# A change to a kernel

A Trainium2 kernel in Tile. Each change is traced through the code before it is run; then its result is given, and at the end why.

## The inputs

From the reference program:

~~~python
D_MODEL = 1024
BATCH = 1
SEQ = 128
DEPTH = 2
DEC_BATCH = 1
DEC_SEQ = 256
PAST_LEN = 128
GRID_W = 64
HA = 4
DK_A = 64
DV_A = 64
WA = HA * DK_A
HB = 4
DQK_B = 32
DV_B = 64
WB = HB * 2 * DQK_B
HC = 4
DK_C = 64
DV_C = 64
WC = HC * DK_C
HD = 4
DK_D = 64
DV_D = 64
WD = HD * DK_D
N_BRANCH = 4
BRANCH_W = 256
FFN_DIM = 2816
SHORT_CONV = 3
CHUNK = 64
Q_BLOCK = 128
ROPE_BASE = 10000.0
EPS = 1e-6
N_MOD = 9
IN_SIZES = (WA, WA, WA, WA, 2 * HA, 2 * HA,
            WB, WB, HB * DV_B,
            WC, WC, WC, WC, 2 * HC, 2 * HC,
            WD, WD, WD, WD,
            N_BRANCH * D_MODEL)
N_IN = sum(IN_SIZES)
kernel_name = 'hybrid_diffusion_trunk_step'
~~~

The reference program's inputs, by name, type and shape:

~~~text
x_prompt: float32 [1, 128, 1024]
x_sample: float32 [1, 256, 1024]
cache_diff_k: float32 [1, 2, 4, 128, 64]
cache_diff_v: float32 [1, 2, 4, 128, 64]
state_delta: float32 [1, 2, 2, 4, 64, 64]
state_mlstm_C: float32 [1, 2, 2, 4, 64, 64]
state_mlstm_n: float32 [1, 2, 2, 4, 64]
state_mlstm_m: float32 [1, 2, 2, 4]
state_ret: float32 [1, 2, 2, 4, 64, 64]
c: float32 [1, 1024]
c_ctx: float32 [1024]
w_ada: float32 [2, 1024, 9216]
b_ada: float32 [2, 9216]
norm_g: float32 [2, 3, 1024]
ffn_w_gate: float32 [2, 2, 1024, 2816]
ffn_w_up: float32 [2, 2, 1024, 2816]
ffn_w_down: float32 [2, 2, 2816, 1024]
w_in: float32 [2, 1024, 7968]
dn_conv_w: float32 [2, 3, 768]
dn_a_log: float32 [2, 2, 4]
dn_dt_bias: float32 [2, 2, 4]
dn_norm_g: float32 [2, 64]
da_qn_g: float32 [2, 32]
da_kn_g: float32 [2, 32]
da_lambda: float32 [2, 4, 32]
da_norm_g: float32 [2, 64]
ml_i_bias: float32 [2, 2, 4]
ml_f_bias: float32 [2, 2, 4]
ml_norm_g: float32 [2, 64]
ret_decay_logit: float32 [2, 2, 4]
ret_norm_g: float32 [2, 64]
w_branch: float32 [2, 4, 256, 1024]
w_out: float32 [2, 1024, 1024]
~~~

## The kernel

This version passes the check below. Parts that the changes do not touch are left out, as marked.

~~~python
import math
from contextlib import ExitStack, contextmanager
import concourse.bass as bass
import concourse.tile as tile
from concourse import mybir
F32 = mybir.dt.float32
F32R = mybir.dt.float32r
I32 = mybir.dt.int32
AF = mybir.ActivationFunctionType
ALU = mybir.AluOpType
AX = mybir.AxisListType.X
PSUM = bass.MemoryType.PSUM
DRAM = bass.MemoryType.DRAM
D = 1024
T = 384
# ... lines 16 to 25 left out
C_CI, C_CF = 2832, 2840
C_DQ, C_DK, C_DV, C_DG = 2848, 3104, 3360, 3616
C_MERGE = 3872
K_ID, K_UF, K_UB, K_LF, K_LB, K_REL, K_PF, K_PB, K_SEL = [128 * i for i in range(9)]
# ... lines 30 to 36 stand in the diff
    i = np.arange(128)
    c = np.zeros((128, NCONST), np.float32)
    c[:, K_ID:K_ID + 128] = np.eye(128)
    c[:, K_UF:K_UF + 128] = i[:, None] <= i[None, :]
# ... lines 41 to 43 left out
    c[:, K_REL:K_REL + 128] = np.abs(i[:, None] - i[None, :])
# ... lines 45 to 51 left out
    f32 = np.float32
    t = np.arange(256)
    freqs = (f32(10000.0) ** (-np.arange(8, dtype=f32) / f32(8))).astype(f32)
    ar = ((t // 64).astype(f32)[:, None] * freqs).astype(f32)
# ... lines 56 to 66 stand in the diff
        self.temps = temps
    def tmp(self, shape, name):
        k = 1 if math.prod(shape[1:]) <= 256 else 2
        return self.temps.tile(shape, F32, tag=f"t{k}", name=name, bufs=(0, NT1, NT2)[k])
    def tile(self, shape, dt, tag=None, name=None, bufs=None):
        return self.r.tile(shape, dt, name=name)
class Trunk:
    def __init__(self, tc, ins, outs, cst, rope):
        self.tc, self.nc = tc, tc.nc
        self.I, self.O = ins, outs
        self.cst_ap, self.rope_ap = cst, rope
        self.es = ExitStack()
    def pool(self, name, bufs=1, space=None, **kw):
        if space is None:
            return self.tc.tile_pool(name=name, bufs=bufs, reuse_waits="tile", **kw)
        return self.tc.tile_pool(name=name, bufs=bufs, space=space, **kw)
    def open_base(self):
        e = self.es.enter_context
        self.const = e(self.pool("const"))
        self.wp = e(self.pool("wp"))
        self.small = e(self.pool("small", bufs=2))
        self.pm = e(self.pool("pm", bufs=4, space=PSUM))
        self.px = e(self.pool("px", bufs=4, space=PSUM))
        self.ring = Ring(e(self.pool("ring")), RING, e(self.pool("temps")))
        self.bp = e(self.pool("bp"))
        self.gp = e(self.pool("gp"))
        self.dr = e(self.tc.tile_pool(name="dr", bufs=2, space=DRAM))
    def k(self, off, n=128):
        return self.cst[:, off:off + n]
    def mmps(self, n=T, name="mm"):
        return self.pm.tile([128, n], F32, tag="mm", name=name)
    def mxps(self, shape, name="mx"):
        return self.px.tile(shape, F32, tag="mx", name=name)
# ... lines 100 to 103 left out
        nc.vector.tensor_scalar(v, src, scale, eps, op0=ALU.mult, op1=ALU.add)
        nc.vector.tensor_scalar(out.bitcast(I32), v.bitcast(I32), -0.5, 1597463007.0, op0=ALU.mult, op1=ALU.add)
        for _ in range(3):
# ... lines 107 to 111 left out
        hi = self.wp.tile(shape, F32R, tag="whi", name="whi", bufs=3)
# ... lines 113 to 117 left out
        raw = self.wp.tile(shape, F32, tag="raw", name="raw", bufs=3)
# ... lines 119 to 124 left out
        nc.tensor.matmul(ps, w[0], x[0], start=start, stop=False)
        nc.tensor.matmul(ps, w[0], x[1], start=False, stop=False)
        nc.tensor.matmul(ps, w[1], x[0], start=False, stop=stop)
    def block(self, ps, w, x, nk=KD):
        for k in range(nk):
            self.mm3(ps, (w[0][:, k], w[1][:, k]), (x[0][:, k], x[1][:, k]), k == 0, k == nk - 1)
    def setup(self):
        nc, I = self.nc, self.I
# ... lines 133 to 139 left out
        if True:
# ... lines 141 to 166 left out
            for b in range(3):
                xr = ip.tile([128, D], F32, tag="xr", name="xr", bufs=2)
                nc.sync.dma_start(xr, I["x_prompt"][0] if b == 0 else I["x_sample"][0, 128 * (b - 1):128 * b])
                for hf in range(2):
                    tp = self.mxps([128, 4, 128])
                    for kk in range(4):
                        c0 = (hf * 4 + kk) * 128
                        nc.tensor.transpose(tp[:, kk], xr[:, c0:c0 + 128], self.k(K_ID))
                    nc.vector.tensor_copy(self.xT[:, 4 * hf:4 * hf + 4, 128 * b:128 * b + 128], tp)
    def ada_rows(self, l, mod, p):
        nc = self.nc
        cond = self.cond.rearrange("p (s k) -> p k s", s=2)
        row = p.tile([2, D], F32, tag="mrow", name="mrow", bufs=2)
        for hf in range(2):
            ps = self.pm.tile([2, 512], F32, tag="mm", name="arow")
            for j in range(2):
                raw = self.wcols(self.I["w_ada"][l], mod * D + 512 * hf + 256 * j)
                for kk in range(KD):
                    nc.tensor.matmul(ps[:, 256 * j:256 * j + 256], cond[:, kk], raw[:, kk],
                                     start=(kk == 0 and j == 0), stop=(kk == KD - 1 and j == 1))
            nc.scalar.copy(row[:, 512 * hf:512 * hf + 512], ps)
        tp = self.mxps([128, 8, 2])
        for kk in range(KD):
            nc.tensor.transpose(tp[:, kk], row[:, 128 * kk:128 * kk + 128], self.k(K_ID)[0:2, 0:2])
        b = self.prm[l][:, R_B + 8 * mod:R_B + 8 * mod + 8]
        nc.vector.tensor_tensor(self.mods[l][:, :, 8 * mod:8 * mod + 8].rearrange("p s k -> p k s"), tp,
                                b.unsqueeze(2).to_broadcast([128, 8, 2]), op=ALU.add)
    def ada(self, l, mod):
        nc = self.nc
# ... lines 196 to 212 stand in the diff
                )
            yield
        ps = self.mxps([128, 2, 8])
        for r in range(4):
# ... lines 217 to 221 left out
        nc.vector.tensor_tensor(self.mods[l][:, :, 8 * mod:8 * mod + 8], ps, b.unsqueeze(1).to_broadcast([128, 2, 8]),
                                op=ALU.add)
        yield
    def ada_jobs(self, l, mods):
        for m in mods:
            yield from self.ada(l, m)
    def sq_begin(self):
        self.sqacc = self.wp.tile([128, T], F32, tag="sqacc", name="sqacc", bufs=1)
        self.sqn = 0
    def sq_add(self, kk):
        nc = self.nc
# ... lines 233 to 239 stand in the diff
    def norm(self, l, n):
        nc = self.nc
        m, prm = self.mods[l], self.prm[l]
        gs = self.small.tile([128, 2, 8], F32, tag="gs", name="gs")
# ... lines 244 to 248 left out
        ps = self.mxps([128, 3])
# ... lines 250 to 252 left out
        r = self.small.tile([128, 3], F32, tag="nr", name="nr")
        self.newton(r, ps, 1.0 / D, EPS, 3)
        rb = self.mxps([128, T])
        for b in range(3):
            nc.tensor.matmul(rb[:, 128 * b:128 * b + 128], r[:, b:b + 1].to_broadcast([128, 128]), self.k(K_ID),
                             start=(b == 0), stop=(b == 2))
# ... lines 259 to 265 stand in the diff
                    t[:, a:e], t[:, a:e], gs[:, s, kk:kk + 1], m[:, s, 3 * n * 8 + kk:3 * n * 8 + kk + 1],
                    op0=ALU.mult, op1=ALU.add,
                )
            nc.scalar.copy(hi[:, kk], t)
            nc.vector.tensor_tensor(lo[:, kk], t, hi[:, kk].bitcast(F32), op=ALU.subtract)
        self.h = (hi, lo)
    def gates(self, l, n, f):
        g = self.small.tile([128, 2, 8], F32, tag="gt", name="gt")
        self.nc.vector.tensor_scalar_mul(g, self.mods[l][:, :, (3 * n + 2) * 8:(3 * n + 3) * 8], f)
        return g
    def resid(self, g, d, ps):
        nc = self.nc
        for s, (a, e) in enumerate(RANGES):
# ... lines 279 to 282 left out
    def ffn(self, l, i, jobs):
        nc, I = self.nc, self.I
        g = None
        def hook(n):
            for _ in range(n):
                next(jobs, None)
        hh, hl = [], []
        for j in range(KF // 2):
            rg = self.wcols(I["ffn_w_gate"][l, i], 256 * j)
            ru = self.wcols(I["ffn_w_up"][l, i], 256 * j)
            for m in range(2):
                f = 2 * j + m
                wg = self.split_unit(rg[:, :, 128 * m:128 * m + 128], [128, KD, 128])
                wu = self.split_unit(ru[:, :, 128 * m:128 * m + 128], [128, KD, 128])
                pg = self.mmps(name="pg")
# ... lines 298 to 304 stand in the diff
                hl.append(self.ring.tile([128, T], F32R, name="hl"))
                nc.scalar.copy(hh[f], sg)
                nc.vector.tensor_tensor(hl[f], sg, hh[f].bitcast(F32), op=ALU.subtract)
# ... lines 308 to 310 left out
        for dg in range(2):
            acc = [self.mmps(name="pd") for _ in range(4)]
            f = 0
            while f < KF:
# ... lines 315 to 318 left out
                for q in range(0, nf, 2):
                    w = self.split_unit(raw[:, q:q + 2], [128, 2, 512])
                    for r in range(2):
                        ff = f + q + r
                        for d in range(4):
                            self.mm3(acc[d], (w[0][:, r, 128 * d:128 * d + 128], w[1][:, r, 128 * d:128 * d + 128]),
# ... lines 325 to 327 left out
            for d in range(4):
                self.resid(g, 4 * dg + d, acc[d])
        for _ in jobs:
            pass
    def proj_fm(self, l, c0, evac):
        raw = self.wcols(self.I["w_in"][l], c0)
# ... lines 334 to 339 left out
        raw = self.wcols(self.I["w_in"][l], c0)
# ... lines 341 to 350 left out
    def proj_gates(self, l, raw=None):
        nc = self.nc
        raw = self.wp.tile([128, KD, 128], F32, tag="raw", name="raw", bufs=3)
# ... lines 354 to 358 left out
        ps = self.mmps()
# ... lines 360 to 371 left out
        nc.vector.tensor_tensor(ov, ov, r.unsqueeze(2).to_broadcast([128, 12, 64]), op=ALU.mult)
# ... lines 373 to 412 left out
    def gate_stage(self, l, keep, p):
        nc, I = self.nc, self.I
# ... lines 415 to 421 left out
        tp = self.mxps([128, 3, 128])
# ... lines 423 to 429 left out
        beta = keep.tile([128, 3, 8], F32, tag="beta", name="beta")
# ... lines 431 to 433 left out
        self.beta = beta
# ... lines 435 to 448 left out
        self.cg = lambda d, b: cs[:, d, b, 0]
# ... lines 450 to 456 left out
        lp = p.tile([128, 3, 36], F32, tag="lp", name="lp")
# ... lines 458 to 470 left out
        be = p.tile([36, 3], F32, tag="be", name="be")
# ... lines 472 to 505 left out
        for b in (1, 2):
            nc.scalar.activation(out=si[:, 128 * b - 128:128 * b], in_=mr[:, 128 * b:128 * b + 128], func=AF.Exp,
                                 scale=-1.0, bias=mp[:, b:b + 1])
# ... lines 509 to 543 left out
    def mix_ret(self, l, p):
        nc, I = self.nc, self.I
# ... lines 546 to 559 left out
        for d in range(2):
            for a in range(2):
                nc.scalar.activation(out=qd[:, d, a], in_=self.k((K_PF, K_PB)[d]), func=AF.Exp,
                                     scale=lg[:, 8 + 2 * d + a:9 + 2 * d + a])
        kd = p.tile([128, 2, 4], F32, name="kd")
# ... lines 565 to 569 left out
        S = self.load_states(p, I["state_ret"][0, l], 64, "rs0")
        S1 = p.tile([128, 2, 2, 2, 64], F32, name="rs1")
        nc.gpsimd.memset(S1, 0.0)
        qT = p.tile([128, 2, T], F32, name="rqT")
# ... lines 574 to 576 left out
        self.proj_fm(l, C_DQ, lambda m, ps: nc.scalar.copy(qT[:, m], ps))
        self.proj_fm(l, C_DK, lambda m, ps: nc.scalar.mul(kT[:, m], ps, 0.125))
        self.proj_tm(l, C_DV, lambda b, ps: nc.scalar.copy(v[:, b], ps))
        self.proj_fm(l, C_DG, lambda m, ps: self.silu_gate(p, gate[:, m], ps))
        qx = p.tile([128, 2, 2, 2, 128], F32, name="rqx")
        for d in range(2):
            for a in range(2):
                nc.gpsimd.tensor_tensor(qx[:, d, a], qT[:, a, 128:T].rearrange("p (b t) -> p b t", b=2),
                                        qd[:, d, a].unsqueeze(1).to_broadcast([128, 2, 128]), op=ALU.mult)
        kx = {}
        def kscaled(b, ds):
            tp = self.mxps([128, 256])
            for a in range(2):
                nc.tensor.transpose(tp[:, 128 * a:128 * a + 128], kT[:, a, 128 * b:128 * b + 128], self.k(K_ID))
            for d in ds:
                t = p.tmp([128, 256], "kx")
                nc.vector.tensor_tensor(t.rearrange("p (h d) -> p h d", h=4), tp.rearrange("p (h d) -> p h d", h=4),
                                        kd[:, d].unsqueeze(2).to_broadcast([128, 4, 64]), op=ALU.mult)
                kx[b, d] = t
        def outer(b, d):
            ps = self.mxps([128, 2, 2, 64])
            for a in range(2):
                nc.tensor.matmul(fl(ps[:, a]), kx[b, d][:, 128 * a:128 * a + 128], v[:, b, 128 * a:128 * a + 128],
                                 start=(a == 0), stop=(a == 1))
# ... lines 601 to 607 stand in the diff
                    hs = slice(64 * r, 64 * r + 64)
# ... lines 609 to 614 stand in the diff
                for d in range(2):
                    for a in range(2):
                        nc.tensor.matmul(ps[:, 128 * a:128 * a + 128], qx[:, d, a, b - 1], fl(state[d][:, d, a]),
                                         start=first, stop=False)
                        first = False
            for h in range(4):
                nc.tensor.matmul(ps[:, 64 * h:64 * h + 64], at[:, h], v[:, b, 64 * h:64 * h + 64],
# ... lines 622 to 627 stand in the diff
            ps = outer(1 + d, d)
            for a in range(2):
                for r in range(2):
# ... lines 631 to 639 stand in the diff
            t = p.tmp([128, 2, 64], "rso")
            for r in range(2):
                hs = slice(64 * r, 64 * r + 64)
                nc.vector.tensor_copy(t[hs], ps[hs, :, r])
                nc.sync.dma_start(self.O["new_ret"][0, l, d].rearrange("(a r) k v -> r k a v", r=2)[r], t[hs])
        return self.finish(p, l, 3, o, gate)
    def mix_mlstm(self, l, p):
        nc, I = self.nc, self.I
        mb = p.tile([128, 2, 4, T], F32, name="mb")
        for d in range(2):
            nc.sync.dma_start(mb[:, d], self.scrM[d].unsqueeze(0).to_broadcast([128, 4, T]))
        sip = self.pair_rows(p, self.scrS, "sip")
        S = self.load_states(p, I["state_mlstm_C"][0, l], 65, "cs0", I["state_mlstm_n"][0, l])
        S1 = p.tile([128, 2, 2, 2, 65], F32, name="cs1")
        nc.gpsimd.memset(S1, 0.0)
        qT = p.tile([128, 2, T], F32, name="cqT")
# ... lines 656 to 659 left out
        self.proj_fm(l, C_CQ, lambda m, ps: nc.scalar.mul(qT[:, m], ps, 0.125))
        self.proj_fm(l, C_CK, lambda m, ps: nc.scalar.copy(kT[:, m], ps))
        self.proj_tm(l, C_CV, lambda b, ps: nc.scalar.copy(v[:, b, :, 0:64], ps.rearrange("p (h d) -> p h d", h=4)))
# ... lines 663 to 681 left out
        kx = {}
# ... lines 683 to 691 left out
        def outer(b, d):
            ps = self.mxps([128, 2, 2, 65])
            for a in range(2):
                nc.tensor.matmul(fl(ps[:, a]), kx[b, d][:, 128 * a:128 * a + 128], fl(v[:, b, 2 * a:2 * a + 2]),
# ... lines 696 to 699 left out
        for d in range(2):
            ps = outer(1 + d, d)
            c = 127 if d == 0 else 128
            for a in range(2):
                for r in range(2):
                    hs = slice(64 * r, 64 * r + 64)
                    nc.vector.scalar_tensor_tensor(S1[hs, d, a, r], S[hs, d, a, r], sip[hs, d, a, c:c + 1],
                                                   ps[hs, a, r], op0=ALU.mult, op1=ALU.add)
        for d in range(2):
            nc.gpsimd.tensor_tensor(sip[:, d], sip[:, d], qT[:, :, 128:T], op=ALU.mult)
        qx = sip
        o = p.tile([128, 3, 256], F32, name="co")
        def attend(b, state):
            ts = slice(128 * b, 128 * b + 128)
            for r in range(2):
                ps = self.mxps([128, 2, 128])
                for a in range(2):
                    hs = slice(64 * r, 64 * r + 64)
# ... lines 718 to 723 stand in the diff
                if state:
                    for a in range(2):
                        nc.tensor.matmul(fl(ps[:, 2 * a:2 * a + 2]), qx[:, d, a, 128 * b - 128:128 * b],
                                         fl(state[d][:, d, a]), start=first, stop=False)
                        first = False
                for h in range(4):
                    nc.tensor.matmul(ps[:, h], mb[:, d, h, ts], v[:, b, h], start=first, stop=(h == 3))
                    first = False
                dn = self.small.tile([128, 4], F32, tag="cdn", name="cdn")
                nc.vector.tensor_scalar(dn, ps[:, :, 64], -1.0, None, op0=ALU.mult)
                nc.vector.tensor_tensor(dn, dn, ps[:, :, 64], op=ALU.max)
                nc.vector.tensor_tensor(dn, dn, self.em[:, d, b], op=ALU.max)
                nc.vector.reciprocal(dn, dn)
                ov = o[:, b].rearrange("p (h d) -> p h d", h=4)
                db = dn.unsqueeze(2).to_broadcast([128, 4, 64])
                if d == 0:
                    nc.vector.tensor_tensor(ov, ps[:, :, 0:64], db, op=ALU.mult)
                else:
# ... lines 742 to 750 stand in the diff
            t = p.tmp([128, 2, 65], "cso")
            for r in range(2):
                hs = slice(64 * r, 64 * r + 64)
                nc.vector.tensor_copy(t[hs], ps[hs, :, r])
                nc.sync.dma_start(self.O["new_mlstm_C"][0, l, d].rearrange("(a r) k v -> r k a v", r=2)[r], t[hs, :, 0:64])
                nc.sync.dma_start(self.O["new_mlstm_n"][0, l, d].rearrange("(a r) (k o) -> r k a o", r=2, o=1)[r],
                                  t[hs, :, 64:65])
        return self.finish(p, l, 2, o, gate)
# ... lines 759 to 765 stand in the diff
        nc.sync.dma_start(gn[:, 1], I["da_kn_g"][l:l + 1].to_broadcast([128, 32]))
        lp = p.tile([128, 2, 2, 32], F32, name="blp")
        nc.sync.dma_start(lp, I["da_lambda"][l].rearrange("a d -> (a d)").unsqueeze(0).to_broadcast([128, 128]).rearrange(
            "p (a b d) -> p a b d", a=2, b=2))
        lam = p.tile([128, 2], F32, name="blam")
        nc.vector.tensor_tensor(lp[:, :, 0], lp[:, :, 0], lp[:, :, 1], op=ALU.mult)
        nc.vector.tensor_reduce(lam, lp[:, :, 0], axis=AX, op=ALU.add)
        nc.scalar.activation(out=lam, in_=lam, func=AF.Exp)
        nlam = p.tile([128, 1], F32, name="bnlam")
        nc.vector.scalar_tensor_tensor(nlam, lam[:, 1:2], -lam0, lam[:, 0:1], op0=ALU.add, op1=ALU.subtract)
        gcol = p.tile([128, 1], F32, name="bgc")
        nc.vector.tensor_scalar_mul(gcol, self.prm[l][:, R_NG + 1:R_NG + 2], 1.0 - lam0)
        x = [p.tile([128, 2, 256], F32, name=f"bx{b}") for b in range(3)]
        v = p.tile([128, 4, 256], F32, name="bv")
        ck = p.tile([128, 4, 64], F32, name="bck")
        nc.sync.dma_start(ck, I["cache_diff_k"][0, l].rearrange("h t d -> t h d"))
        nc.sync.dma_start(v[:, 3].rearrange("p (h d) -> p h d", h=4), I["cache_diff_v"][0, l].rearrange("h t d -> t h d"))
        self.proj_tm(l, C_BQ, lambda b, ps: nc.scalar.copy(x[b][:, 0], ps))
        self.proj_tm(l, C_BK, lambda b, ps: nc.scalar.copy(x[b][:, 1], ps))
        self.proj_tm(l, C_BV, lambda b, ps: nc.scalar.copy(v[:, b], ps))
        nc.sync.dma_start(self.O["new_diff_v"][0, l].rearrange("h t d -> t h d"), v[:, 0].rearrange("p (h d) -> p h d", h=4))
        kTs = p.tile([128, 2, T], F32, name="bkTs")
        kTp = p.tile([128, 2, 128], F32, name="bkTp")
        qT = p.tile([128, 3, 2, 128], F32, name="bqT")
        tp = self.mxps([128, 2, 128])
        for a in range(2):
            nc.tensor.transpose(tp[:, a], fl(ck[:, 2 * a:2 * a + 2]), self.k(K_ID))
        nc.scalar.copy(kTs[:, :, 0:128], tp)
        ss = p.tile([128, 3, 16], F32, name="bss")
        rr = p.tile([128, 3, 16], F32, name="brr")
        for b in (1, 2, 0):
            xf = fl(x[b])
            sq = p.tmp([128, 512], "bsq")
            nc.scalar.activation(out=sq, in_=xf, func=AF.Square)
            nc.vector.tensor_reduce(ss[:, b], sq.rearrange("p (g d) -> p g d", d=32), axis=AX, op=ALU.add)
            self.newton(rr[:, b], ss[:, b], 1.0 / 32, EPS, 16)
            xg = xf.rearrange("p (g d) -> p g d", d=32)
            nc.vector.tensor_tensor(xg, xg, rr[:, b].unsqueeze(2).to_broadcast([128, 16, 32]), op=ALU.mult)
            for i in range(2):
                xi = x[b][:, i].rearrange("p (g d) -> p g d", d=32)
                nc.gpsimd.tensor_tensor(xi, xi, gn[:, i].unsqueeze(1).to_broadcast([128, 8, 32]), op=ALU.mult)
            if b == 0:
                nc.sync.dma_start(self.O["new_diff_k"][0, l].rearrange("h t d -> t h d"),
# ... lines 809 to 820 stand in the diff
                nc.tensor.transpose(tp[:, i], xf[:, 128 * i:128 * i + 128], self.k(K_ID))
            nc.vector.tensor_copy(qT[:, b], tp[:, 0:2])
# ... lines 823 to 858 stand in the diff
        z = self.bp.tile([128, 2, T], F32, name="az", bufs=1)
        cw = self.prm[l][:, R_CV:R_CV + 18].rearrange("p (t f) -> p t f", t=3)
        qk = [self.bp.tile([128, 512], F32, name=f"aqk{b}", bufs=1) for b in range(3)]
        v = self.bp.tile([128, 3, 256], F32, name="av_", bufs=1)
        ys = {}
        def conv(f, ps):
            x = p.tile([128, 388], F32, tag="ax", name="ax", bufs=3)
# ... lines 866 to 868 left out
            nc.scalar.copy(x[:, 1:129], ps[:, 0:128])
            nc.scalar.copy(x[:, 131:387], ps[:, 128:T])
            y = p.tile([128, 386], F32, tag="ay", name="ay", bufs=6)
# ... lines 872 to 880 left out
        for b in range(3):
            c0 = 0 if b == 0 else 130 + 128 * (b - 1)
            tp = self.mxps([128, 4, 128])
            for f in range(4):
                nc.tensor.transpose(tp[:, f], ys[f][:, c0:c0 + 128], self.k(K_ID))
            nc.scalar.copy(qk[b], fl(tp))
            tp = self.mxps([128, 2, 128])
            for f in range(2):
# ... lines 889 to 899 stand in the diff
        for d in range(2):
            nc.vector.tensor_copy(el[:, d], qx[:, d, :, 127 if d == 0 else 128])
        kd = p.tile([128, 2, 3, 4], F32, name="akd")
# ... lines 903 to 909 stand in the diff
        for d in range(2):
            nc.vector.tensor_tensor(eg[:, d], eg[:, d], self.beta[:, :, 4 * d:4 * d + 4], op=ALU.mult)
        ss = p.tile([128, 3, 8], F32, name="ass")
        for b in range(3):
            sq = p.tmp([128, 512], "asq")
            nc.scalar.activation(out=sq, in_=qk[b], func=AF.Square)
            nc.vector.tensor_reduce(ss[:, b], sq.rearrange("p (g d) -> p g d", d=64), axis=AX, op=ALU.add)
# ... lines 917 to 920 left out
        for b in range(3):
            g = qk[b].rearrange("p (g d) -> p g d", d=64)
            nc.vector.tensor_tensor(g, g, rr[:, b].unsqueeze(2).to_broadcast([128, 8, 64]), op=ALU.mult)
            tp = self.mxps([128, 2, 2, 128])
            for i in range(4):
                nc.tensor.transpose(tp[:, i % 2, 1 - i // 2], qk[b][:, 128 * i:128 * i + 128], self.k(K_ID))
            nc.scalar.copy(kq[:, b], tp)
        for d in range(2):
# ... lines 929 to 938 stand in the diff
                nc.scalar.activation(out=w, in_=w, func=AF.Exp)
        for b in range(3):
            for r in range(2):
                ps = self.mxps([128, 2, 2, 128])
                hs = slice(64 * r, 64 * r + 64)
                for a in range(2):
                    nc.tensor.matmul(fl(ps[:, a]), kq[hs, b, a, 0], fl(kq[hs, b, a]), start=(a == 0), stop=(a == 1))
# ... lines 946 to 961 stand in the diff
        nc.gpsimd.memset(X.rearrange("p a b -> p (a b)")[:, ::33], 1.0)
        nc.sync.dma_start(M[0:48], s1[0:12].rearrange("u q i j -> (u q) i j"))
        nc.sync.dma_start(P[64:112], s1[12:24].rearrange("u q i j -> (u q) i j"))
        nc.vector.tensor_copy(M[64:112], P[64:112].rearrange("p i j -> p j i"))
        Pf = P.rearrange("p a b -> p (a b)")
        for r in range(1, 32):
            pr = Pf[:, 0:r * r].rearrange("p (c k) -> p c k", c=r)
            nc.vector.tensor_tensor(pr, X[:, 0:r, 0:r].rearrange("p k c -> p c k"),
                                    M[:, r, 0:r].unsqueeze(1).to_broadcast([112, r, r]), op=ALU.mult)
            nc.vector.tensor_reduce(X[:, r, 0:r], pr, axis=AX, op=ALU.add, negate=True)
# ... lines 972 to 974 left out
        nc.gpsimd.memset(R, 0.0)
        for q in range(4):
            qs = slice(32 * q, 32 * q + 32)
            nc.sync.dma_start(R[qs, :, qs], s2[:, q].rearrange("u i j -> i u j"))
# ... lines 979 to 1004 stand in the diff
                    nc.tensor.matmul(ps[:, 128 * a:128 * a + 128], kq[:, b, a, 0], fl(state[:, d, a]),
# ... lines 1006 to 1011 stand in the diff
                                 start=(h == 0), stop=(h == 3))
# ... lines 1013 to 1025 stand in the diff
                for a in range(2):
                    nc.tensor.matmul(ps[:, 128 * a:128 * a + 128], qx[:, d, a, 128 * b - 128:128 * b], fl(state[:, d, a]),
# ... lines 1028 to 1034 stand in the diff
                nc.vector.tensor_tensor(o[:, b], o[:, b], ps, op=ALU.add)
# ... lines 1036 to 1069 stand in the diff
        br = [self.bp.tile([128, 2, T], F32R, tag=f"br{i}", name="brs", bufs=1) for i in range(2)]
        nc.scalar.copy(br[0], o)
        nc.vector.tensor_tensor(br[1], o, br[0].bitcast(F32), op=ALU.subtract)
        raws = [self.load_raw(I["w_branch"][l, m, :, 512 * i:512 * i + 512].rearrange("(k p) n -> p k n", p=128),
                              [128, 2, 512]) for i in range(2)]
        for j in range(4):
            rg = self.wcols(I["w_in"][l], C_MERGE + 1024 * m + 256 * j)
            if j % 2 == 0:
                wb = self.split_unit(raws[j // 2], [128, 2, 512])
            for q in range(2):
                d = 2 * j + q
# ... lines 1081 to 1087 stand in the diff
                for kk in range(2):
                    self.mm3(pb, (wb[0][:, kk, c], wb[1][:, kk, c]), (br[0][:, kk], br[1][:, kk]), kk == 0, kk == 1)
                if first:
                    nc.vector.scalar_tensor_tensor(y[:, d], s, 1.0, pb, op0=ALU.add, op1=ALU.mult)
# ... lines 1092 to 1094 left out
    def mixers(self, l):
        nc = self.nc
        with ExitStack() as es:
            e = es.enter_context
            xs = self.dr.tile([128, KD, T], F32, tag="xs", name="xs", bufs=1)
            nc.sync.dma_start(xs, self.xT)
            y = self.wp.tile([128, KD, T], F32, tag="xy", name="y", bufs=1)
            p = self.ring
            self.gate_stage(l, self.gp, p)
            br = {}
# ... lines 1105 to 1110 stand in the diff
            for i, m in enumerate((3, 2, 1, 0)):
                self.merge(l, m, br[m], y, i == 0)
            g = self.gates(l, 1, 0.5)
            hi = self.wp.tile([128, KD, T], F32R, tag="hhi", name="yhi", bufs=1)
            lo = self.wp.tile([128, KD, T], F32R, tag="hlo", name="ylo", bufs=1)
            for k in range(KD):
                nc.scalar.copy(hi[:, k], y[:, k])
                nc.vector.tensor_tensor(lo[:, k], y[:, k], hi[:, k].bitcast(F32), op=ALU.subtract)
            self.xT = self.wp.tile([128, KD, T], F32, tag="xy", name="xT", bufs=1)
# ... lines 1120 to 1128 left out
    def store(self):
        nc = self.nc
        fp = self.ring
# ... lines 1132 to 1169 left out
def build(nc, shapes):
    ins = {n: nc.dram_tensor(f"in_{n}", s, F32, kind="ExternalInput").ap() for n, s in shapes.items()}
    outs = {n: nc.dram_tensor(f"out_{n}", s, F32, kind="ExternalOutput").ap() for n, s in _OUTS.items()}
    cst = ins.pop("cst")
    rope = ins.pop("rope")
# ... lines 1175 to 1186 left out
~~~

## The check

Each version is built for the chip and then run in the instruction-level simulator with its race detector on. The run must end, and the outputs must be finite and agree with the reference within bounds. A version can fail by a data race, a semaphore race, a deadlock, NaN or inf, wrong values, a read of memory that it has not written, or a refusal by the build. The simulator fills memory that was never written with NaN and refuses most reads of bytes that still belong to an earlier tile. Tile gives a tile its slot at its first write; tiles of one tag take their slots in the order in which the code first writes them, while other ready work may be reordered; a deadlock over slots is found when the kernel is built. The race detector takes semaphore waits and drains, with what follows from them, as order. Queue order serves between TensorE's matmuls and transposes, except in the row-tile case below; on another engine it does not order a compute instruction's write after an earlier compute instruction's read, whatever the distance. It also counts as data races, when nothing orders them, two engines on one PSUM bank and 32-partition quadrant, reads included; two matmuls from different row tiles of one tiling mode into one bank and quadrant; and two Pool instructions in which different Q7 cores both read or both write the same 16 partitions, the cores being counted from each operand's start partition. A wait on an engine's compute instruction covers its earlier compute instructions. Most reads of SBUF or PSUM bytes last written under another tensor's name are refused, padding included.

## Change 1, to the kernel above

~~~diff
--- before.py
+++ after.py
@@ -30,7 +30,7 @@
 K_KP = K_SEL + 512
 K_ONE = K_KP + 2
 NCONST = K_ONE + 2
-RING, NT1, NT2 = 256 * 275, 8, 4
+RING, NT1, NT2 = 256 * 306, 8, 5
 R_G, R_B, R_CV, R_NG, R_RT, R_N = 0, 24, 96, 114, 118, 122
 def host_constants():
     import numpy as np
@@ -56,11 +56,15 @@
     ac = ((t % 64).astype(f32)[:, None] * freqs).astype(f32)
     cos32 = np.concatenate([np.cos(ar), np.cos(ar), np.cos(ac), np.cos(ac)], 1)
     sin32 = np.concatenate([-np.sin(ar), np.sin(ar), -np.sin(ac), np.sin(ac)], 1)
-    rope = np.stack([np.tile(cos32, (1, 8)), np.tile(sin32, (1, 8))], 1).astype(f32)
-    rope = np.ascontiguousarray(rope.reshape(2, 128, 2, 256).transpose(1, 0, 2, 3))
+    rope = np.stack([cos32, sin32], 1).astype(f32)
+    rope = np.ascontiguousarray(rope.reshape(2, 128, 2, 32).transpose(1, 0, 2, 3))
     return c, rope
 def fl(ap):
     return ap.rearrange("p a b -> p (a b)")
+def lockstep(*tasks):
+    tasks = list(tasks)
+    while tasks:
+        tasks = [t for t in tasks if next(t, t) is not t]
 class Ring:
     def __init__(self, pool, size, temps):
         self.r = pool.ring(size)
@@ -196,17 +200,17 @@
         xa = self.wp.tile([128, 2, 32], F32, tag="xa", name="xa", bufs=2)
         for j in range(4):
             raw = self.wcols(self.I["w_ada"][l], mod * D + 256 * j)
-            acc = [self.wp.tile([128, 256], F32, tag="acc", name="acc", bufs=4) for _ in range(2)]
+            acc = [self.ring.tmp([128, 256], "acc") for _ in range(2)]
             nc.vector.tensor_scalar_mul(acc[0], raw[:, 0], self.cond[:, 0:1])
             nc.scalar.mul(acc[1], raw[:, 0], self.cond[:, 8:9])
             for kk in range(1, KD):
                 nc.vector.scalar_tensor_tensor(
                     acc[0], raw[:, kk], self.cond[:, kk:kk + 1], acc[0], op0=ALU.mult, op1=ALU.add)
-                t = self.wp.tile([128, 256], F32, tag="acc", name="acct", bufs=4)
+                t = self.ring.tmp([128, 256], "acct")
                 nc.scalar.mul(t, raw[:, kk], self.cond[:, 8 + kk:9 + kk])
                 nc.gpsimd.tensor_tensor(acc[1], acc[1], t, op=ALU.add)
             for s in range(2):
-                tr = self.wp.tile([128, 256], F32, tag="acc", name="accr", bufs=4)
+                tr = self.ring.tmp([128, 256], "accr")
                 nc.vector.transpose(tr, acc[s])
                 nc.vector.tensor_reduce(
                     xa[:, s, 8 * j:8 * j + 8], tr.rearrange("p (a b) -> p a b", b=32), axis=AX, op=ALU.add
@@ -233,7 +237,7 @@
         if self.sqn == 0:
             nc.scalar.activation(out=self.sqacc, in_=self.xT[:, kk], func=AF.Square)
         else:
-            t = self.wp.tile([128, T], F32, tag="sqt", name="sqt", bufs=2)
+            t = self.ring.tmp([128, T], "sqt")
             nc.scalar.activation(out=t, in_=self.xT[:, kk], func=AF.Square)
             nc.vector.tensor_tensor(self.sqacc, self.sqacc, t, op=ALU.add)
         self.sqn += 1
@@ -259,7 +263,7 @@
         hi = self.wp.tile([128, KD, T], F32R, tag="hhi", name="hhi", bufs=1)
         lo = self.wp.tile([128, KD, T], F32R, tag="hlo", name="hlo", bufs=1)
         for kk in range(KD):
-            t = self.wp.tile([128, T], F32, tag="nt", name="nt", bufs=2)
+            t = self.ring.tmp([128, T], "nt")
             nc.vector.tensor_tensor(t, rb, self.xT[:, kk], op=ALU.mult)
             for s, (a, e) in enumerate(RANGES):
                 nc.gpsimd.tensor_scalar(
@@ -298,7 +302,7 @@
                 self.block(pg, wg, self.h)
                 pu = self.mmps(name="pu")
                 self.block(pu, wu, self.h)
-                sg = self.wp.tile([128, T], F32, tag="nt", name="sg", bufs=2)
+                sg = self.ring.tmp([128, T], "sg")
                 nc.scalar.activation(out=sg, in_=pg, func=AF.Silu)
                 nc.vector.tensor_tensor(sg, sg, pu, op=ALU.mult)
                 hh.append(self.ring.tile([128, T], F32R, name="hh"))
@@ -601,7 +605,7 @@
             return ps
         o = p.tile([128, 3, 256], F32, name="ro")
         def attend(b, state):
-            at = p.tmp([128, 4, 128], "rat")
+            at = p.tile([128, 4, 128], F32, name="rat")
             for r in range(2):
                 ps = self.mxps([128, 2, 128])
                 for a in range(2):
@@ -609,6 +613,7 @@
                     ts = slice(128 * b, 128 * b + 128)
                     nc.tensor.matmul(ps[:, a], kT[hs, a, ts], qT[hs, a, ts], start=(a == 0), stop=(a == 1))
                 nc.vector.tensor_tensor(at[:, r::2], ps, dm[:, 0, r::2], op=ALU.mult)
+                yield
             ps = self.mxps([128, 256])
             first = True
             if state:
@@ -622,6 +627,7 @@
                                  start=first, stop=(h == 3))
                 first = False
             nc.scalar.copy(o[:, b], ps)
+            yield
         kscaled(1, (0,))
         kscaled(2, (1,))
         for d in range(2):
@@ -631,9 +637,7 @@
                     hs = slice(64 * r, 64 * r + 64)
                     nc.vector.scalar_tensor_tensor(S1[hs, d, a, r], S[hs, d, a, r], cd[hs, 2 * d + a:2 * d + a + 1],
                                                    ps[hs, a, r], op0=ALU.mult, op1=ALU.add)
-        attend(1, (S, S1))
-        attend(2, (S1, S))
-        attend(0, None)
+        lockstep(attend(1, (S, S1)), attend(2, (S1, S)), attend(0, None))
         kscaled(0, (0, 1))
         for d in range(2):
             ps = outer(0, d)
@@ -718,6 +722,7 @@
                     nc.tensor.matmul(ps[:, a], kT[hs, a, ts], qT[hs, a, ts], start=(a == 0), stop=(a == 1))
                 for d in range(2):
                     nc.vector.tensor_tensor(mb[:, d, r::2, ts], mb[:, d, r::2, ts], ps, op=ALU.mult)
+                yield
             for d in range(2):
                 ps = self.mxps([128, 4, 65])
                 first = True
@@ -742,9 +747,8 @@
                     t = p.tmp([128, 4, 64], "cot")
                     nc.vector.tensor_tensor(t, ps[:, :, 0:64], db, op=ALU.mult)
                     nc.gpsimd.tensor_tensor(ov, ov, t, op=ALU.add)
-        attend(1, (S, S1))
-        attend(2, (S1, S))
-        attend(0, None)
+                yield
+        lockstep(attend(1, (S, S1)), attend(2, (S1, S)), attend(0, None))
         kscaled(0, (0, 1))
         for d in range(2):
             ps = outer(0, d)
@@ -759,7 +763,7 @@
     def mix_attn(self, l, p):
         nc, I = self.nc, self.I
         lam0 = 0.8 - 0.6 * math.exp(-0.3 * l)
-        rope = p.tile([128, 2, 2, 256], F32, name="rope")
+        rope = p.tile([128, 2, 2, 32], F32, name="rope")
         nc.sync.dma_start(rope, self.rope_ap)
         gn = p.tile([128, 2, 32], F32, name="bgn")
         nc.sync.dma_start(gn[:, 0], I["da_qn_g"][l:l + 1].to_broadcast([128, 32]))
@@ -809,12 +813,13 @@
                                   x[0][:, 1].rearrange("p (h d) -> p h d", h=4))
             else:
                 t = p.tmp([128, 2, 256], "brt")
-                for i in range(2):
-                    nc.vector.tensor_tensor(
-                        t[:, i].rearrange("p (g a e) -> p g a e", a=2, e=8),
-                        x[b][:, i].rearrange("p (g a e) -> p g a e", a=2, e=8)[:, :, ::-1],
-                        rope[:, b - 1, 1].rearrange("p (g a e) -> p g a e", a=2, e=8), op=ALU.mult)
-                nc.gpsimd.tensor_tensor(x[b], x[b], rope[:, b - 1, 0].unsqueeze(1).to_broadcast([128, 2, 256]), op=ALU.mult)
+                for a in range(2):
+                    xv, tv = (fl(y).rearrange("p (h g a e) -> p h g a e", g=2, a=2, e=8) for y in (x[b], t))
+                    sn = rope[:, b - 1, 1].rearrange("p (g a e) -> p g a e", a=2, e=8)[:, :, a]
+                    nc.vector.tensor_tensor(tv[:, :, :, a], xv[:, :, :, 1 - a],
+                                            sn.unsqueeze(1).to_broadcast([128, 16, 2, 8]), op=ALU.mult)
+                xv = fl(x[b]).rearrange("p (h e) -> p h e", e=32)
+                nc.gpsimd.tensor_tensor(xv, xv, rope[:, b - 1, 0].unsqueeze(1).to_broadcast([128, 16, 32]), op=ALU.mult)
                 nc.gpsimd.tensor_tensor(x[b], x[b], t, op=ALU.add)
             tp = self.mxps([128, 4, 128])
             for i in range(4):
@@ -823,36 +828,47 @@
             nc.vector.tensor_copy(kTp if b == 0 else kTs[:, :, 128 * b:128 * b + 128], tp[:, 2:4])
         o = p.tile([128, 3, 256], F32, name="bo")
         scale = 32 ** -0.5
-        for b in (1, 2, 0):
+        def scores(b, h):
             kb = (0,) if b == 0 else (3, 1, 2)
             n = 128 * len(kb)
+            a, r = h // 2, h % 2
+            mx = self.small.tile([128, 2], F32, tag="bmx", name="bmx")
+            rs = self.small.tile([128, 2], F32, tag="bsum", name="bsum")
+            ps = []
+            for i in range(2):
+                hs = slice(64 * r + 32 * i, 64 * r + 32 * i + 32)
+                ps.append(self.mxps([128, n]))
+                nc.tensor.matmul(ps[i], qT[hs, b, a], (kTp if b == 0 else kTs)[hs, a], start=True, stop=True,
+                                 tile_position=(64 * r + 32 * i, 0))
+                nc.vector.tensor_reduce(mx[:, i:i + 1], ps[i], axis=AX, op=ALU.max)
+            nc.vector.tensor_scalar_mul(mx, mx, -scale)
+            es = [p.tmp([128, n], "be") for _ in range(2)]
+            for i in range(2):
+                nc.scalar.activation(out=es[i], in_=ps[i], func=AF.Exp, bias=mx[:, i:i + 1], scale=scale,
+                                     accum_out=rs[:, i:i + 1])
+            return b, h, kb, es, rs
+        def weigh(b, h, kb, es, rs):
+            nc.vector.reciprocal(rs, rs)
+            nc.vector.tensor_tensor(rs[:, 1:2], rs[:, 1:2], nlam, op=ALU.mult)
+            nc.vector.tensor_scalar_mul(es[1], es[1], rs[:, 1:2])
+            nc.vector.scalar_tensor_tensor(es[0], es[0], rs[:, 0:1], es[1], op0=ALU.mult, op1=ALU.add)
+            tp = self.mxps([128, len(kb), 128])
+            for i in range(len(kb)):
+                nc.tensor.transpose(tp[:, i], es[0][:, 128 * i:128 * i + 128], self.k(K_ID))
+            pT = p.tmp([128, len(kb), 128], "bpT")
+            nc.scalar.copy(pT, tp)
+            op = self.mxps([128, 64])
+            for i, kk in enumerate(kb):
+                nc.tensor.matmul(op, pT[:, i], v[:, kk, 64 * h:64 * h + 64], start=(i == 0), stop=(i == len(kb) - 1))
+            nc.scalar.copy(o[:, b, 64 * h:64 * h + 64], op)
+        ahead = None
+        for b in (1, 2, 0):
             for h in range(4):
-                a, r = h // 2, h % 2
-                es, rs = [], self.small.tile([128, 2], F32, tag="bsum", name="bsum")
-                for i in range(2):
-                    hs = slice(64 * r + 32 * i, 64 * r + 32 * i + 32)
-                    ps = self.mxps([128, n])
-                    nc.tensor.matmul(ps, qT[hs, b, a], (kTp if b == 0 else kTs)[hs, a], start=True, stop=True,
-                                     tile_position=(64 * r + 32 * i, 0))
-                    mx = self.small.tile([128, 1], F32, tag="bmx", name="bmx")
-                    nc.vector.tensor_reduce(mx, ps, axis=AX, op=ALU.max)
-                    nc.vector.tensor_scalar_mul(mx, mx, -scale)
-                    e = p.tmp([128, n], "be")
-                    nc.scalar.activation(out=e, in_=ps, func=AF.Exp, bias=mx, scale=scale, accum_out=rs[:, i:i + 1])
-                    es.append(e)
-                nc.vector.reciprocal(rs, rs)
-                nc.vector.tensor_tensor(rs[:, 1:2], rs[:, 1:2], nlam, op=ALU.mult)
-                nc.vector.tensor_scalar_mul(es[1], es[1], rs[:, 1:2])
-                nc.vector.scalar_tensor_tensor(es[0], es[0], rs[:, 0:1], es[1], op0=ALU.mult, op1=ALU.add)
-                tp = self.mxps([128, len(kb), 128])
-                for i in range(len(kb)):
-                    nc.tensor.transpose(tp[:, i], es[0][:, 128 * i:128 * i + 128], self.k(K_ID))
-                pT = p.tmp([128, len(kb), 128], "bpT")
-                nc.scalar.copy(pT, tp)
-                op = self.mxps([128, 64])
-                for i, kk in enumerate(kb):
-                    nc.tensor.matmul(op, pT[:, i], v[:, kk, 64 * h:64 * h + 64], start=(i == 0), stop=(i == len(kb) - 1))
-                nc.scalar.copy(o[:, b, 64 * h:64 * h + 64], op)
+                nxt = scores(b, h)
+                if ahead is not None:
+                    weigh(*ahead)
+                ahead = nxt
+        weigh(*ahead)
         return self.finish(p, l, 1, o, None, gcol)
     def mix_delta(self, l, p):
         nc, I = self.nc, self.I
@@ -889,11 +905,12 @@
                 nc.tensor.transpose(tp[:, f], ys[4 + f][:, c0:c0 + 128], self.k(K_ID))
             nc.scalar.copy(v[:, b], fl(tp))
         yield
-        W = p.tile([128, 2, 3, 4, 128], F32, name="aW")
+        R = p.tile([128, 24, 128], F32, name="aR")
+        W = [[p.tile([128, 4, 128], F32, name="aW") for _ in range(3)] for _ in range(2)]
         for d in range(2):
             for b in range(3):
                 nc.sync.dma_start(
-                    W[:, d, b],
+                    W[d][b],
                     self.scrA[4 * d:4 * d + 4, 128 * b:128 * b + 128].unsqueeze(0).to_broadcast([128, 4, 128]))
         qx = self.pair_rows(p, self.scrE, "aqx")
         el = p.tile([128, 2, 2], F32, name="ael")
@@ -903,7 +920,7 @@
         eg = p.tile([128, 2, 3, 4], F32, name="aeg")
         for d in range(2):
             for b in range(3):
-                nc.vector.tensor_tensor(kd[:, d, b], W[:, d, b, :, 127 if d == 0 else 0], self.cg(d, b), op=ALU.subtract)
+                nc.vector.tensor_tensor(kd[:, d, b], W[d][b][:, :, 127 if d == 0 else 0], self.cg(d, b), op=ALU.subtract)
                 nc.vector.tensor_copy(eg[:, d, b], self.cg(d, b))
         nc.scalar.activation(out=kd, in_=kd, func=AF.Exp)
         nc.scalar.activation(out=eg, in_=eg, func=AF.Exp)
@@ -929,10 +946,10 @@
             for b in (1, 2):
                 ts = slice(128 * b - 128, 128 * b)
                 nc.gpsimd.tensor_tensor(qx[:, d, :, ts], qx[:, d, :, ts], kq[:, b, :, 1], op=ALU.mult)
-        Z = p.tile([128, 2, 3, 4, 128], F32, name="aZ")
+        Z = [p.tile([128, 3, 4, 128], F32, name="aZ") for _ in range(2)]
         for d in range(2):
             for b in range(3):
-                w = W[:, d, b]
+                w = W[d][b]
                 for h in range(4):
                     nc.vector.tensor_scalar(w[:, h], w[:, h], self.cg(d, b)[:, h:h + 1], None, op0=ALU.subtract)
                 nc.vector.scalar_tensor_tensor(w, w, -1.0, w, op0=ALU.mult, op1=ALU.min)
@@ -946,16 +963,16 @@
                 for d in range(2):
                     for a in range(2):
                         h = 2 * a + r
-                        nc.vector.scalar_tensor_tensor(Z[:, d, b, h], ps[:, a, 0], self.beta[:, b, 4 * d + h:4 * d + h + 1],
-                                                       W[:, d, b, h], op0=ALU.mult, op1=ALU.mult)
-                    nc.vector.tensor_tensor(W[:, d, b, r::2], W[:, d, b, r::2], ps[:, :, 1], op=ALU.mult)
+                        nc.vector.scalar_tensor_tensor(Z[d][:, b, h], ps[:, a, 0], self.beta[:, b, 4 * d + h:4 * d + h + 1],
+                                                       W[d][b][:, h], op0=ALU.mult, op1=ALU.mult)
+                    nc.vector.tensor_tensor(W[d][b][:, r::2], W[d][b][:, r::2], ps[:, :, 1], op=ALU.mult)
         s1 = self.dr.tile([24, 4, 32, 32], F32, tag="scr1", name="scr1")
         s2 = self.dr.tile([24, 4, 32, 32], F32, tag="scr2", name="scr2")
-        Zu = Z.rearrange("p d b h t -> p (d b h) t")
         for q in range(4):
             qs = slice(32 * q, 32 * q + 32)
-            nc.sync.dma_start(s1[:, q].rearrange("u i j -> i u j"), Zu[qs, :, qs])
-        R = p.tile([128, 24, 128], F32, name="aR")
+            for d in range(2):
+                nc.sync.dma_start(s1[12 * d:12 * d + 12, q].rearrange("u i j -> i u j"),
+                                  Z[d].rearrange("p b h t -> p (b h) t")[qs, :, qs])
         M, X, P = (fl(R)[0:112, 1024 * i:1024 * i + 1024].rearrange("p (a b) -> p a b", a=32) for i in range(3))
         nc.gpsimd.memset(M, 0.0)
         nc.gpsimd.memset(X, 0.0)
@@ -979,26 +996,28 @@
         R = R.rearrange("p (d b h) t -> p d b h t", d=2, b=3)
         for d in range(2):
             for b in range(3):
-                nc.gpsimd.tensor_tensor(Z[:, d, b], Z[:, d, b],
+                nc.gpsimd.tensor_tensor(Z[d][:, b], Z[d][:, b],
                                         self.k((K_LF, K_LB)[d]).unsqueeze(1).to_broadcast([128, 4, 128]), op=ALU.mult)
-                nc.gpsimd.tensor_tensor(W[:, d, b], W[:, d, b],
+                nc.gpsimd.tensor_tensor(W[d][b], W[d][b],
                                         self.k((K_UF, K_UB)[d]).unsqueeze(1).to_broadcast([128, 4, 128]), op=ALU.mult)
         S = self.load_states(p, I["state_delta"][0, l], 64, "as0")
         S1 = p.tile([128, 2, 2, 2, 64], F32, name="as1")
         nc.gpsimd.memset(S1, 0.0)
         o = p.tile([128, 3, 256], F32, name="ao")
+        yield
         seen = set()
         def h4(ap):
             return ap.rearrange("p (h d) -> p h d", h=4)
-        def step(b, d, state):
+        def step(b, d, state, after):
             x0 = p.tmp([128, 256], "ax0")
             x = p.tmp([128, 256], "axx")
             nc.vector.tensor_tensor(h4(x), h4(v[:, b]),
                                     self.beta[:, b, 4 * d:4 * d + 4].unsqueeze(2).to_broadcast([128, 4, 64]), op=ALU.mult)
             gp = self.mxps([128, 4, 128])
             for h in range(4):
-                nc.tensor.matmul(gp[:, h], Z[:, d, b, h], R[:, d, b, h], start=(h == 0), stop=(h == 3))
-            nc.scalar.copy(Z[:, d, b], gp)
+                nc.tensor.matmul(gp[:, h], Z[d][:, b, h], R[:, d, b, h], start=(h == 0), stop=(h == 3))
+            nc.scalar.copy(Z[d][:, b], gp)
+            yield
             if state is not None:
                 ps = self.mxps([128, 256])
                 for a in range(2):
@@ -1006,6 +1025,7 @@
                                      start=(a == 0), stop=(a == 1))
                 nc.vector.tensor_tensor(h4(x0), h4(ps), eg[:, d, b].unsqueeze(2).to_broadcast([128, 4, 64]), op=ALU.mult)
                 nc.vector.tensor_tensor(x, x, x0, op=ALU.subtract)
+                yield
             ps = self.mxps([128, 256])
             for h in range(4):
                 nc.tensor.matmul(ps[:, 64 * h:64 * h + 64], R[:, d, b, h], x[:, 64 * h:64 * h + 64],
@@ -1013,13 +1033,25 @@
             x0 = p.tmp([128, 256], "ax0")
             nc.scalar.copy(x0, ps)
             x = x0
+            yield
             for _ in range(3):
                 ps = self.mxps([128, 256])
                 for h in range(4):
-                    nc.tensor.matmul(ps[:, 64 * h:64 * h + 64], Z[:, d, b, h], x[:, 64 * h:64 * h + 64],
+                    nc.tensor.matmul(ps[:, 64 * h:64 * h + 64], Z[d][:, b, h], x[:, 64 * h:64 * h + 64],
                                      start=(h == 0), stop=(h == 3))
                 x = p.tmp([128, 256], "axx")
                 nc.vector.tensor_tensor(x, x0, ps, op=ALU.subtract)
+                yield
+            if after is not None:
+                kx = p.tmp([128, 256], "akx")
+                nc.vector.tensor_tensor(h4(kx), h4(qk[b][:, 256:512]),
+                                        kd[:, d, b].unsqueeze(2).to_broadcast([128, 4, 64]), op=ALU.mult)
+                ps = self.mxps([128, 2, 2, 64])
+                for a in range(2):
+                    nc.tensor.matmul(fl(ps[:, a]), kx[:, 128 * a:128 * a + 128], x[:, 128 * a:128 * a + 128],
+                                     start=(a == 0), stop=(a == 1))
+                after(d, ps)
+                yield
             ps = self.mxps([128, 256])
             first = True
             if state is not None:
@@ -1028,7 +1060,7 @@
                                      start=first, stop=False)
                     first = False
             for h in range(4):
-                nc.tensor.matmul(ps[:, 64 * h:64 * h + 64], W[:, d, b, h], x[:, 64 * h:64 * h + 64],
+                nc.tensor.matmul(ps[:, 64 * h:64 * h + 64], W[d][b][:, h], x[:, 64 * h:64 * h + 64],
                                  start=first, stop=(h == 3))
                 first = False
             if b in seen:
@@ -1036,34 +1068,21 @@
             else:
                 nc.scalar.copy(o[:, b], ps)
                 seen.add(b)
-            return x
-        def update(b, d, x):
-            kx = p.tmp([128, 256], "akx")
-            nc.vector.tensor_tensor(h4(kx), h4(qk[b][:, 256:512]), kd[:, d, b].unsqueeze(2).to_broadcast([128, 4, 64]),
-                                    op=ALU.mult)
-            ps = self.mxps([128, 2, 2, 64])
-            for a in range(2):
-                nc.tensor.matmul(fl(ps[:, a]), kx[:, 128 * a:128 * a + 128], x[:, 128 * a:128 * a + 128],
-                                 start=(a == 0), stop=(a == 1))
-            return ps
-        for d in range(2):
-            x = step(1 + d, d, S)
-            ps = update(1 + d, d, x)
+            yield
+        def carry(d, ps):
             for a in range(2):
                 for r in range(2):
                     hs = slice(64 * r, 64 * r + 64)
                     nc.vector.scalar_tensor_tensor(S1[hs, d, a, r], S[hs, d, a, r], el[hs, d, a:a + 1],
                                                    ps[hs, a, r], op0=ALU.mult, op1=ALU.add)
-        for d in range(2):
-            step(2 - d, d, S1)
-        for d in range(2):
-            x = step(0, d, None)
-            ps = update(0, d, x)
+        def final(d, ps):
             t = p.tmp([128, 2, 64], "aso")
             for r in range(2):
                 hs = slice(64 * r, 64 * r + 64)
                 nc.vector.tensor_copy(t[hs], ps[hs, :, r])
                 nc.sync.dma_start(self.O["new_delta"][0, l, d].rearrange("(a r) k v -> r k a v", r=2)[r], t[hs])
+        lockstep(step(1, 0, S, carry), step(2, 1, S, carry), step(0, 0, None, final), step(0, 1, None, final))
+        lockstep(step(2, 0, S1, None), step(1, 1, S1, None))
         yield self.finish(p, l, 0, o, z)
     def merge(self, l, m, o, y, first):
         nc, I = self.nc, self.I
@@ -1081,7 +1100,7 @@
                 w = self.split_unit(rg[:, :, 128 * q:128 * q + 128], [128, KD, 128])
                 ps = self.mmps(name="mg")
                 self.block(ps, w, self.h)
-                s = self.wp.tile([128, T], F32, tag="nt", name="mgs", bufs=2)
+                s = self.ring.tmp([128, T], "mgs")
                 nc.scalar.activation(out=s, in_=ps, func=AF.Tanh, scale=0.5)
                 pb = self.mmps(name="pb")
                 c = slice(128 * (d % 4), 128 * (d % 4) + 128)
@@ -1105,6 +1124,7 @@
             br[3] = self.mix_ret(l, p)
             br[2] = self.mix_mlstm(l, p)
             A = self.mix_delta(l, p)
+            next(A)
             next(A)
             br[1] = self.mix_attn(l, p)
             br[0] = next(A)
~~~

### Trace

1. The hunks in order.
- Constants: ring 275→306 units of 256 bytes; tag t1 keeps 8 slots and t2 goes 4→5.
- Rope table: last dimension 256→32. `lockstep` is added.
- `ada`, `sq_add`, `norm`, `ffn` and `merge`: scratch moves from `wp` tags acc, sqt and nt to t1/t2.
- `mix_ret`: `rat` goes from t2 to the ring; `attend` becomes a generator.
- `mix_mlstm`: `attend` becomes a generator.
- `mix_attn`: the rope arithmetic changes; `scores` runs one head ahead of `weigh`.
- `mix_delta`: R is created first, W splits in six and Z in two, there is a second yield, and `step` becomes a generator run in `lockstep`.
- `mixers`: one more `next(A)`.

2. Space. Removed per partition: acc 4×1024 = 4096, sqt 2×1536 = 3072, nt 2×1536 = 3072, together 10240 bytes. Added: ring 31×256 = 7936, and one t2 slot of 512 fp32 = 2048, together 9984. `bmx` grows from 4 to 8 bytes in each of two slots. The net is about 256 bytes less, so SBUF does not grow.

3. Rope shapes. `np.stack([cos32, sin32], 1)` is (256,2,32); reshape and transpose give (128,2,2,32), matching the tile. Is the rotation still the same? Formerly flat group index g=0..15 of a 256-wide half took sin at column 16g+8a+e, which repeats every 32. Now h=0..15 covers both halves, g=0..1, and `sn` picks (g,a,e) of the 32. `tv[:, :, :, a]` takes `xv[:, :, :, 1 - a]`, the swap that `::-1` made. For a=0 the factor is −sin, for a=1 +sin, as before. Operands are partition plus (16,2,8), three free dimensions like the old reversed pattern. Every byte of t is written over a=0,1 before `tensor_tensor(x[b], x[b], t)`. The values agree.

4. `ada`: t1 holds acc[0], acc[1], one `acct` per trip, then `accr`. At kk=1 three are live; at kk=7 at most a few unretired `acct`, each freed by its own Pool add. No tile crosses a yield except `xa`, which stays in `wp`. `sqt`, `nt`, `sg` and `mgs` are 384 wide, thus t2, each ended before later work depends on its slot.

5. `lockstep` itself: `next(t, t) is not t` drops a task only when exhausted, and the list preserves order. In `mix_ret` three `rat` tiles stay live, so the ring tile rather than a shared t2 slot holds each across yields. Both halves `at[:, 0::2]` and `at[:, 1::2]` are written in trips r=0 and r=1, before the output matmuls. `ps` and `first` are local to each generator, and no PSUM tile crosses a yield. In `mix_mlstm`, `mb[:, d, r::2, ts]` is disjoint in b; `cdn` and `cot` end before the yield. Both S1 directions were written earlier.

6. `mix_attn` slots: can running ahead exhaust t2? First writes for b=1: e0,e1 (head 0), e2,e3 (head 1), pT0. That is five tiles, exactly NT2. Then e4,e5 need e0,e1: e1 ends at the `scalar_tensor_tensor`, e0 at the transposes feeding pT0. Then pT1 can take pT0's slot, freed by head 0's `op` matmuls. A middle trip repeats this. For b=0, n=128 goes to t1, where five of eight suffice; at the boundary both tags carry only part of the load. `bsum` has two slots and two live; head n+2 writes `rs` after `weigh(n)` is issued, so that wait resolves.

7. `mix_attn` PSUM: order is ps0, ps1 of head n+1, then tp, op of head n. With four mx slots, heads 0 and 1 fill them; tp0 takes the first slot that head 0's Exp frees, op0 the second. Head 2 needs head 1's Exp, whose destinations e2,e3 were free. No cycle forms. The two score matmuls use different row tiles, but `ps.append(self.mxps([128, n]))` gives each its own bank; bank reuse waits for the reader. Exp waits on `mx`, made by the reductions of both tiles, so VectorE and ScalarE do not meet in one bank. The PSUM page of the Trainium skill makes any two engines in one bank and quadrant a collision, and these dependencies exclude it.

8. `mix_delta` indices. W[d][b], Z[d][:, b, h] and `kd` from column 127 or 0 keep the old elements. The s1 store takes rows 12d..12d+11 with (b h) = 4b+h, the former u = 12d+4b+h; shapes are [32,12,32] on both sides. Partition stays dim 0. R's earlier creation adds no earlier read; its first printed write remains a memset of the M view.

9. `step` values. The four first tasks read S or no state. `carry` writes S1[...,0] from step(1,0) and S1[...,1] from step(2,1), both before the second `lockstep` reads S1. That second call pairs (2,0) and (1,1), as `step(2 - d, d, S1)` did. `seen`: step(0,0) copies o block 0 and step(0,1) adds; blocks 1 and 2 are copied by the first call and added by the second. The unwritten `x0` of a stateless step is never read.

10. t1 under four tasks (a,b with state, c,d without). Round 1: 4 x. Round 2: x0a and x0b come and go; c,d replace x by x0'. Round 3: a,b gain x0', c,d gain x1: six live. Round 4: a,b gain x1: eight, and x2c needs a slot. x1c is read last by the matmul that precedes x2c's subtraction, so it frees first. Later rounds swap one for one; `akx` comes after x0' ends, and `aso` after `akx` is read. Eight slots suffice.

11. Ring with the second yield: delta's tiles now stay live while attention is traced, and attention's tmps precede the steps' tmps on the same tags, so an overlap would lock. Delta: R, W, Z 3×12288 = 36864; qx 4096; kq 6144; S and S1 4096; o 3072; small ones 416 when rounded to 32. Sum 54688. Attention: rope 512, gn 256, lp 512, three scalars 96, x 6144, v 4096, ck 1024, kTs 3072, kTp 1024, qT 3072, ss and rr 384, o 3072. Sum 23264. Together 77952, against 306×256 = 78336; 384 bytes remain.

12. That margin holds only if `finish` takes nothing lasting from the ring and a wrap wastes little. `finish`, the kq and load_states lines and the ring's wrap rule are not printed, so neither question can be settled; the printed tiles fit.

13. Weighing: shapes, bytes, slots and orders close on the printed lines. The riskiest new access is attention's last ring tile `bo` next to the still-live `aR`, closed by `RING, NT1, NT2 = 256 * 306, 8, 5` against 77952 bytes. Should it fail, the expected form is a slot deadlock at build. The forecast is a pass.

Verdict before the run: it passes the check (chance of passing: 70 in 100).

### Result

The version deadlocked.

~~~text
DeadlockException: Deadlock detected!
Tile brs_7050 (needed by I-7052, InstTensorCopy from kernel.py::1090) is waiting for a slot of tag 'br0' of pool 'bp' (bufs=1); all of that tag's slots are held by brs_6714.
Tile mg_6812 (needed by I-6813, InstMatmult from kernel.py::129) is waiting for a slot of tag 'mm' of pool 'pm' (bufs=4); all of that tag's slots are held by mg_6732, mg_6771, pb_6759, pb_6798.
Tile whi_6888 (needed by I-6890, InstTensorCopy from kernel.py::118) is waiting for a slot of tag 'whi' (without tag= or offset=, a tile's tag is its name) of pool 'wp' (bufs=3); all of that tag's slots are held by whi_6724, whi_6808, whi_6847.
Tile bo_5997 (needed by I-6038, InstTensorCopy from kernel.py::863) is waiting for a slot of tag 'ring_76_144' of pool 'ring' (bufs=1); live tiles on the bytes of that tag's free slots: aR_5325.
Tile raw_7054 (needed by I-7055, InstDMACopy from kernel.py::123) is waiting for a slot of tag 'raw' (without tag= or offset=, a tile's tag is its name) of pool 'wp' (bufs=3); all of that tag's slots are held by raw_6720, raw_6886, raw_6970.
Tile mx_6100 (needed by I-6101, InstMatmult from kernel.py::841) is waiting for a slot of tag 'mx' (without tag= or offset=, a tile's tag is its name) of pool 'px' (bufs=4); all of that tag's slots are held by mx_6034, mx_6062, mx_6090, mx_6097.
If the tiles on a line above must be live at the same time, raise bufs= for their tag or give some of them another tag.
If tiles on the same bytes must be live at the same time, give one of them other bytes, for example with offset= or a larger ring window.
  line 1204, in kernel: build(nc, {n: a.shape for n, a in arrays.items()})
  line 1195, in build: with tile.TileContext(nc) as tc:
~~~

## Trying a fix

Steps 11 to 13 already named this spot. `bo_5997` waits for tag `ring_76_144`, whose bytes hold live `aR_5325`; their 77952 bytes leave 384 of 78336, and likely a wrap exceeds that. Attention must finish before the steps release R, so R must not share bytes with attention's tiles, and bytes outside the ring are one cure: the idle 12288-byte `xy` slot fits.

~~~diff
--- before.py
+++ after.py
@@ -906,5 +906,5 @@
             nc.scalar.copy(v[:, b], fl(tp))
         yield
-        R = p.tile([128, 24, 128], F32, name="aR")
+        R = self.wp.tile([128, 24, 128], F32, tag="xy", name="aR", bufs=1)
         W = [[p.tile([128, 4, 128], F32, name="aW") for _ in range(3)] for _ in range(2)]
         for d in range(2):
~~~

R is 12288 bytes, exactly the size of `y` and `xT`, so `xy` does not grow. xT goes to `xs` beforehand, and y is first written by the merges, after R's last read. The ring span falls to 65664 bytes, leaving 12672 for wrap waste. The risks are a left-out reader of xT, a large ring tile in `finish`, and a hidden t1 or t2 wait. None appears in the printed lines, so a pass is likelier. Chance of passing: 82 in 100.

The patched version passed the check.

The run confirms that taking R out of the ring removes the deadlock; it was not run on a chip. The patch cures the fault and keeps the rest of the change. R now waits for the last use of xT, and `y` for R's last read, so the first merge can no longer start writing `y` before the steps have read R for the last time. The try's "likely a wrap exceeds that" rests on an unprinted ring rule; rounding would do as well.

## Why change 1 failed

Live tiles may not share ring bytes, as the message says. aR is released only after the `step` matmuls that read `R[:, d, b, h]`. Those are written after attention and need mx slots behind attention's, while attention's weighted outputs must be copied into `bo` before their own mx slots come free. So bo waits for aR, aR for the steps, the steps for mx, and mx for bo.

Before the change a single `next(A)` preceded attention, so aR was made after attention's tiles and none of them had to pass it.

The ring's rounding is not printed. With 32-byte pieces the named tiles take the trace's total; with 256-byte pieces they take 79616 bytes, 311 units against 306. Rounding or wrap waste likely decided.

On a chip. The build stops while the instructions are being ordered, so no program exists and nothing reaches a chip.

The trace in hindsight. Step 11 reached the place and steps 12 and 13 let it go. Step 11 summed small tiles "when rounded to 32" and found "384 bytes remain", which assumes a piece size and a waste-free wrap that no line supports. Step 12 rightly said that the wrap rule is not printed, but its "the printed tiles fit" rests on the same rounding, and step 13 closed the risk with the bare total.

The named sizes recount correctly. The narrow tiles el, kd, eg, two ss, two rr, and lam, nlam, gcol make ten pieces, so 256-byte pieces, which `256 * 306` may suggest, would already overrun the window. The patched version takes 12288 bytes out of this span, enough for either rounding and for a wrap gap.

Step 7's "No cycle forms" held only with bo's bytes free: it never asked what `nc.scalar.copy(o[:, b, 64 * h:64 * h + 64], op)` waits for. Step 13 did name the form of failure, a slot deadlock at build.

To carry over. When a yield is moved so that one stage's ring tiles stay live through another stage, require room for both sets with each small tile rounded up and a wrap gap, or show that the release of the earlier tiles does not wait on the later stage. While the rounding and the wrap rule are unknown, a margin of a few hundred bytes settles nothing.
